# A change to a kernel

A Trainium2 kernel in Tile. Each change is traced through the code before it is run; then its result is given, and at the end why.

## The inputs

From the reference program:

~~~python
D_MODEL = 1024
BATCH = 1
SEQ = 1024
DEPTH = 1
CTX_LEN = 256
GRID_W = 64
A_HEADS = 4
A_DK = 128
A_DV = 128
A_KW = A_HEADS * A_DK
A_VW = A_HEADS * A_DV
A_CHUNK = 64
B_GROUPS = 4
B_GW = 128
B_W = B_GROUPS * B_GW
B_CHUNK = 2 * GRID_W
D_FF = -(-8 * D_MODEL // (3 * 256)) * 256
N_MOD = 6
EPS = 1e-6
CTX_STATE_COLS = 2 * A_KW + A_VW
SPLIT_IDX = (A_KW, 2 * A_KW, 2 * A_KW + A_VW, 3 * A_KW + A_VW, 3 * A_KW + 2 * A_VW,
             3 * A_KW + 2 * A_VW + B_W, 3 * A_KW + 2 * A_VW + 2 * B_W,
             3 * A_KW + 2 * A_VW + 2 * B_W + D_MODEL)
IN_COLS = 3 * A_KW + 2 * A_VW + 2 * B_W + 2 * D_MODEL
kernel_name = 'hybrid_hgrn2_chunkmlp_dit_block'
_drawn_inputs = setup_inputs
def setup_inputs(seed: int = 0) -> dict:
    key = jax.random.key(seed)
    ks = jax.random.split(key, 21)
    nrm = lambda k, shape, s: jax.random.normal(k, shape, jnp.float32) * s
    return {
        'x': nrm(ks[0], (BATCH, SEQ, D_MODEL), 1.0),
        'c': nrm(ks[1], (BATCH, D_MODEL), 1.0),
        'ctx': nrm(ks[2], (BATCH, CTX_LEN, D_MODEL), 1.0),
        'c_ctx': nrm(ks[3], (D_MODEL,), 1.0),
        'w_mod': nrm(ks[4], (DEPTH, D_MODEL, N_MOD * D_MODEL), 0.5 * D_MODEL ** -0.5),
        'b_mod': nrm(ks[5], (DEPTH, N_MOD * D_MODEL), 0.01),
        'g_mix': 1.0 + nrm(ks[6], (DEPTH, D_MODEL), 0.1),
        'g_ffn': 1.0 + nrm(ks[7], (DEPTH, D_MODEL), 0.1),
        'w_in': nrm(ks[8], (DEPTH, D_MODEL, IN_COLS), D_MODEL ** -0.5),
        'lb_gamma': nrm(ks[9], (DEPTH + 1, 2, A_KW), 0.5),
        'g_norm_a': 1.0 + nrm(ks[10], (DEPTH, A_DV), 0.1),
        'ln_v_g': 1.0 + nrm(ks[11], (DEPTH, B_W), 0.1),
        'ln_v_b': nrm(ks[12], (DEPTH, B_W), 0.02),
        'w_s': nrm(ks[13], (DEPTH, B_GROUPS, B_CHUNK, B_CHUNK), 0.5 * B_CHUNK ** -0.5),
        'b_s': 1.0 + nrm(ks[14], (DEPTH, B_GROUPS, B_CHUNK), 0.1),
        'w_pa': nrm(ks[15], (DEPTH, A_VW, D_MODEL), A_VW ** -0.5),
        'w_pb': nrm(ks[16], (DEPTH, B_W, D_MODEL), B_W ** -0.5),
        'w_o': nrm(ks[17], (DEPTH, D_MODEL, D_MODEL), D_MODEL ** -0.5),
        'w_up': nrm(ks[18], (DEPTH, D_MODEL, 2 * D_FF), D_MODEL ** -0.5),
        'w_down': nrm(ks[19], (DEPTH, D_FF, D_MODEL), D_FF ** -0.5),
        'g_final': 1.0 + nrm(ks[20], (D_MODEL,), 0.1),
    }
def setup_inputs(seed=0):
    import zlib
    import numpy as np
    out = dict(_drawn_inputs(seed))
    spreads = {}
    factors = {'ctx': 21.605,
     'c_ctx': 8.0,
     'b_mod': 5.243,
     'g_norm_a': 4.447,
     'ln_v_g': 8.0,
     'ln_v_b': 61.009,
     'b_s': 4.914}
    for name, (base, spread) in spreads.items():
        noise = np.random.default_rng([zlib.crc32(name.encode()), seed]).standard_normal(out[name].shape)
        drawn = base * np.exp(spread * noise) if base else spread * noise
        out[name] = __import__('jax').numpy.asarray(drawn.astype(out[name].dtype))
    for name, factor in factors.items():
        out[name] = (out[name] * factor).astype(out[name].dtype)
    return out
~~~

## The kernel

This version passes the check below.

~~~python
from contextlib import ExitStack
import concourse.bass as bass
import concourse.tile as tile
from concourse import mybir
from concourse.masks import make_identity
from concourse._compat import with_exitstack
F32 = mybir.dt.float32
F32R = mybir.dt.float32r
U8 = mybir.dt.uint8
AF = mybir.ActivationFunctionType
ALU = mybir.AluOpType
PSUM = bass.MemoryType.PSUM
DRAM = bass.MemoryType.DRAM
P = 128
D = 1024
KT = D // P
T = 1024
TT = T // P
HALF = 512
CTX = 256
NH = 4
CH = 64
NP = T // P
DFF = 2816
NFF = DFF // P
EPS = 1e-6
COL = dict(ff=0, fb=512, i=1024, q=1536, og=2048, u=2560, v=3072, ga=3584, gb=4608)
C_C, C_X, C_GM, C_GF, C_LB, C_GN, C_BM, NROW = 0, 8, 16, 24, 32, 48, 49, 97
NS = 31
LAST = 3
H0, H1 = slice(0, HALF), slice(HALF, T)
HS = (H0, H1)
def blk(i):
    return slice(i * P, (i + 1) * P)
@with_exitstack
def block_kernel(ctx: ExitStack, tc: tile.TileContext,
                 x, c, ctxt, c_ctx, w_mod, b_mod, g_mix, g_ffn, w_in, lb_gamma, g_norm_a,
                 ln_v_g, ln_v_b, w_s, b_s, w_pa, w_pb, w_o, w_up, w_down, g_final, out):
    nc = tc.nc
    act, dve, pool, pe = nc.scalar, nc.vector, nc.gpsimd, nc.tensor
    load, store = nc.sync.dma_start, nc.scalar.dma_start
    x, ctxt, out = x[0], ctxt[0], out[0]
    w_mod, w_in, w_pa, w_pb, w_o, w_up, w_down = (
        w[0] for w in (w_mod, w_in, w_pa, w_pb, w_o, w_up, w_down))
    const = ctx.enter_context(tc.tile_pool(name="const", bufs=1))
    small = ctx.enter_context(tc.tile_pool(name="small", bufs=4))
    wp = ctx.enter_context(tc.tile_pool(name="wp", bufs=1))
    slots = ctx.enter_context(tc.tile_pool(name="slots", bufs=NS))
    dram = ctx.enter_context(tc.tile_pool(name="dram", bufs=1, space=DRAM))
    acc = ctx.enter_context(tc.tile_pool(name="acc", bufs=4, space=PSUM))
    aux = ctx.enter_context(tc.tile_pool(name="aux", bufs=2, space=PSUM))
    aux2 = ctx.enter_context(tc.tile_pool(name="aux2", bufs=2, space=PSUM))
    def slot(name, shape=(P, T), dtype=F32):
        return slots.tile(list(shape), dtype, name=name, tag="s", bufs=NS)
    def op_slot(name):
        return slot(name, (P, 2, HALF), F32R)
    def raw_(name="raw"):
        return wp.tile([P, T], F32, name=name, tag="raw", bufs=4)
    def ev_(name="ev"):
        return wp.tile([P, HALF], F32, name=name, tag="ev", bufs=8)
    def gl_(name="gl"):
        return wp.tile([P, HALF], F32, name=name, tag="gl", bufs=4)
    def psum(name="acc"):
        return acc.tile([P, HALF], F32, name=name, tag="acc")
    def psx(name="aux"):
        return aux.tile([P, HALF], F32, name=name, tag="aux")
    def psy(name="aux2"):
        return aux2.tile([P, HALF], F32, name=name, tag="aux2")
    def split_into(o, v, hi_eng=act, lo_eng=dve):
        n = v.shape[-1]
        h, l = o[:, 0, :n], o[:, 1, :n]
        (act.copy if hi_eng is act else hi_eng.tensor_copy)(h, v)
        lo_eng.tensor_tensor(l, v, h.bitcast(F32), op=ALU.subtract)
        return o
    def wop(v, lo_eng=dve):
        return split_into(wp.tile([P, 2, HALF], F32R, name="op", tag="op", bufs=7), v, lo_eng=lo_eng)
    def load_cols(w, c0, kt):
        raw = raw_()[:, :kt * P]
        load(out=raw.rearrange("p (k n) -> p k n", n=P),
             in_=w[:, c0:c0 + P].rearrange("(k p) n -> p k n", p=P))
        return raw
    def load_cols2(w, c0, kt):
        raw = raw_()[:, :kt * P]
        return raw, load(out=raw.rearrange("p (k n) -> p k n", n=P),
                         in_=w[:, c0:c0 + P].rearrange("(k p) n -> p k n", p=P))
    def load_rows(w, k2, c0):
        raw = raw_()
        load(out=raw.rearrange("p (k n) -> p k n", n=HALF),
             in_=w[k2 * 256:(k2 + 1) * 256, c0:c0 + HALF].rearrange("(k p) n -> p k n", p=P))
        return raw
    def mm3(ps, lhs, rhs, first, last, cont=False):
        lh, ll = lhs
        rh, rl = rhs
        pe.matmul(ps, lh, rh, start=first, stop=False, skip_group_check=cont)
        pe.matmul(ps, lh, rl, start=False, stop=False, skip_group_check=cont)
        pe.matmul(ps, ll, rh, start=False, stop=last, skip_group_check=cont)
    def hl(o, s=slice(None)):
        return o[:, 0, s], o[:, 1, s]
    def row_step(w, c0, k2, srcs, banks, lo_eng=dve):
        raw = load_rows(w, k2, c0)
        for j in range(2):
            k = 2 * k2 + j
            o = wop(raw[:, HS[j]], lo_eng)
            for src, ps in zip(srcs, banks):
                mm3(ps, src(k), hl(o), k == 0, k == KT - 1)
    def row_section(w, c0, srcs, banks, evac, lo_eng=dve):
        for k2 in range(KT // 2):
            row_step(w, c0, k2, srcs, banks, lo_eng)
        for n, ps in enumerate(banks):
            evac(n, ps)
    def strassen(ra, rb, ops, kh):
        n = kh * P
        a11, a12, a21, a22 = ra[:, :n], ra[:, n:2 * n], rb[:, :n], rb[:, n:2 * n]
        def st():
            return wp.tile([P, HALF], F32, name="st", tag="st", bufs=4)[:, :n]
        def prod(ps, a, name, first, cont):
            o = wop(a)
            for k in range(kh):
                mm3(ps, hl(o, blk(k)), hl(ops[name][k]), first and k == 0, k == kh - 1, cont)
        s1, s2, s3, s4 = (st() for _ in range(4))
        X, Y, Z, W = (psum() for _ in range(4))
        prod(X, a11, "B11", True, False)
        m1 = ev_("m1")
        act.copy(m1, X)
        pool.tensor_tensor(s1, a21, a22, op=ALU.add)
        pool.tensor_tensor(s2, s1, a11, op=ALU.subtract)
        prod(Y, s2, "T2", True, False)
        dve.tensor_tensor(m1, Y, m1, op=ALU.add)
        prod(Z, s1, "T1", True, False)
        m5 = ev_("m5")
        act.copy(m5, Z)
        pool.tensor_tensor(s3, a11, a21, op=ALU.subtract)
        prod(W, s3, "T3", True, False)
        u3 = ev_("u3")
        dve.tensor_tensor(u3, W, m1, op=ALU.add)
        prod(X, a12, "B21", False, True)
        pool.tensor_tensor(s4, a12, s2, op=ALU.subtract)
        prod(Z, s4, "B22", False, True)
        c12 = ev_("c12")
        dve.tensor_tensor(c12, Z, m1, op=ALU.add)
        pool.tensor_tensor(u3, u3, m5, op=ALU.add)
        prod(W, a22, "T4", False, True)
        dve.tensor_tensor(m1, W, m1, op=ALU.add)
        return X, c12, m1, u3
    def combine(x11, x12, x21, x22, k, ops):
        t1 = ev_("t1")
        dve.tensor_tensor(t1, x12, x11, op=ALU.subtract)
        t3 = ev_("t3")
        pool.tensor_tensor(t3, x22, x12, op=ALU.subtract)
        t2, t4 = x22, x12
        dve.tensor_tensor(t2, x22, t1, op=ALU.subtract)
        dve.tensor_tensor(t4, x21, t2, op=ALU.subtract)
        for nm, v in (("T2", t2), ("T1", t1), ("T3", t3), ("T4", t4)):
            ops[nm][k] = split_into(op_slot(nm), v)
    def new_ops():
        return {nm: [None] * 4 for nm in ("B11", "B12", "B21", "B22", "T1", "T2", "T3", "T4")}
    ident = const.tile([P, P], F32, name="ident")
    make_identity(nc, ident)
    ones = const.tile([P, P], F32, name="ones")
    dve.memset(ones, 1.0)
    epsc = const.tile([P, 1], F32, name="epsc")
    dve.memset(epsc, EPS)
    cols = const.tile([P, NROW], F32, name="cols")
    sc = const.tile([P, KT, 2], F32, name="sc")
    lb = const.tile([P, 8], F32, name="lb")
    oml = const.tile([P, 8], F32, name="oml")
    noml = const.tile([P, 8], F32, name="noml")
    modc = const.tile([P, 6, KT], F32, name="modc")
    A1 = const.tile([P, KT, 2], F32, name="A1")
    B1 = const.tile([P, KT, 2], F32, name="B1")
    bm1 = const.tile([P, KT], F32, name="bm1")
    A2 = const.tile([P, KT], F32, name="A2")
    mask_f = const.tile([P, P], U8, name="mask_f")
    mask_b = const.tile([P, P], U8, name="mask_b")
    def dtile(name, shape=(P, T)):
        return dram.tile(list(shape), F32, name=name)
    pd = {(nm, j): dtile(f"{nm}{j}") for nm, n in (("ff", 4), ("fb", 4), ("q", 4), ("og", 4), ("u", 4),
                                                   ("ga", 8), ("gb", 8)) for j in range(n)}
    Id = [dtile(f"Id{t}", (P, HALF)) for t in range(TT)]
    Vd = [dtile(f"Vd{t}", (P, HALF)) for t in range(TT)]
    PBd = [dtile(f"PBd{m}") for m in range(KT)]
    X1d = [dtile(f"X1d{t}") for t in range(TT)]
    Gd = [dtile(f"Gd{m}") for m in range(NFF)]
    rows = slot("rows")[:, :P]
    r = lambda ap, pat, **k: ap.rearrange(pat, **k)
    load(out=rows[C_C:C_C + 8], in_=r(c, "a (k p) -> (a k) p", p=P))
    load(out=rows[C_X:C_X + 8], in_=r(c_ctx, "(k p) -> k p", p=P))
    load(out=rows[C_GM:C_GM + 8], in_=r(g_mix, "a (k p) -> (a k) p", p=P))
    load(out=rows[C_GF:C_GF + 8], in_=r(g_ffn, "a (k p) -> (a k) p", p=P))
    load(out=rows[C_LB:C_LB + 16], in_=r(lb_gamma, "l d (h p) -> (l d h) p", p=P))
    load(out=rows[C_GN:C_GN + 1], in_=g_norm_a)
    load(out=rows[C_BM:C_BM + 48], in_=r(b_mod, "a (k p) -> (a k) p", p=P))
    gate0 = [None]
    def load_mod(f):
        ts = []
        for j in range(2):
            w_ = slot("wm")
            gate0[0] = load(out=w_.rearrange("p (k n) -> p k n", n=P),
                 in_=w_mod[:, j * D + f * P:j * D + (f + 1) * P].rearrange("(k p) n -> p k n", p=P))
            ts.append(w_)
        return ts
    xt = [slot(f"xt{t}") for t in range(TT)]
    wm = [load_mod(0)]
    for t in range(4):
        load(out=xt[t], in_=x[blk(t), :])
    wm.append(load_mod(1))
    for t in range(4, TT):
        load(out=xt[t], in_=x[blk(t), :])
    pt = psx()
    pe.transpose(pt[:, :NROW], rows[:NROW, :], ident[:NROW, :NROW])
    dve.tensor_copy(cols, pt[:, :NROW])
    for j, base in ((0, C_C), (1, C_X)):
        act.activation(sc[:, :, j], cols[:, base:base + 8], AF.Silu)
    dve.tensor_scalar(bm1, cols[:, C_BM + 8:C_BM + 16], 1.0, None, op0=ALU.add)
    def rms(z, o, junk):
        ss = small.tile([P, 1], F32, name="ss")
        act.activation(junk, z, AF.Square, accum_out=ss)
        rs = small.tile([P, 1], F32, name="rs")
        act.activation(rs, ss, AF.Sqrt, scale=1.0 / D, bias=epsc)
        dve.reciprocal(rs, rs)
        if o is not None:
            dve.tensor_scalar(o, z, rs, None, op0=ALU.mult)
        return rs
    def columns(j, f, sh, scl):
        ps = psx()
        pe.matmul(ps[:, 0:1], sh, ones[:, 0:1], start=True, stop=True)
        pe.matmul(ps[:, 1:2], scl, ones[:, 0:1], start=True, stop=True)
        dve.tensor_scalar(B1[:, f, j:j + 1], ps[:, 0:1], cols[:, C_BM + f:C_BM + f + 1], None, op0=ALU.add)
        dve.tensor_scalar(A1[:, f, j:j + 1], ps[:, 1:2], bm1[:, f:f + 1], cols[:, C_GM + f:C_GM + f + 1],
                          op0=ALU.add, op1=ALU.mult)
    def mods(f):
        ws = wm[f] if f < 2 else load_mod(f)
        a = [wp.tile([P, HALF], F32, name="acm", tag="st", bufs=4)[:, :P] for _ in range(2)]
        for j in range(2):
            for k in range(KT):
                rk = ws[j][:, blk(k)]
                if k == 0:
                    dve.tensor_scalar(a[j], rk, sc[:, k, 0:1], None, op0=ALU.mult)
                else:
                    dve.scalar_tensor_tensor(a[j], rk, sc[:, k, 0:1], a[j], op0=ALU.mult, op1=ALU.add)
        columns(0, f, a[0], a[1])
    def to_features(src, f, a, b, z):
        ps = psx()
        for i, s in enumerate(src):
            pe.transpose(ps[:, blk(i)], s[:, blk(f)], ident)
        act.activation(z, ps[:, :len(src) * P], AF.Identity, scale=a, bias=b)
    H = new_ops()
    def lat(t):
        s = blk(t % 4)
        half = t // 4
        return lambda k: hl(H[("B11", "B12", "B21", "B22")[2 * (k // 4) + half]][k % 4], s)
    def save_rows(dst):
        def ev(n, ps):
            e = ev_()
            act.copy(e, ps)
            store(out=dst[n], in_=e)
        return ev
    junk = slot("junk")
    banks = [psum() for _ in range(4)] + [psy() for _ in range(2)]
    for k2 in range(KT // 2):
        for f in (2 * k2, 2 * k2 + 1):
            mods(f)
            for h_ in range(2):
                if f == 0:
                    for t in range(4 * h_, 4 * h_ + 4):
                        rms(xt[t], xt[t], junk)
                z = ev_("hf")
                to_features(xt[4 * h_:4 * h_ + 4], f, A1[:, f, 0:1], B1[:, f, 0:1], z)
                nm = ("B11", "B12", "B21", "B22")[2 * (f // 4) + h_]
                H[nm][f % 4] = split_into(op_slot(nm), z)
        row_step(w_in, COL["i"], k2, [lat(t) for t in range(6)], banks, pool)
    for t in range(6):
        save_rows(Id)(t, banks[t])
    row_section(w_in, COL["i"], [lat(6), lat(7)], [psum(), psum()], lambda n, ps: save_rows(Id)(6 + n, ps), pool)
    ax = []
    for j in range(2):
        a = slot("ax")
        for k in range(KT):
            raw = slot("rawm")
            with tc.issue_after(gate0[0].ins):
                load(out=raw, in_=w_mod[blk(k), j * D:(j + 1) * D])
            if k == 0:
                dve.tensor_scalar(a, raw, sc[:, k, 1:2], None, op0=ALU.mult)
            else:
                dve.scalar_tensor_tensor(a, raw, sc[:, k, 1:2], a, op0=ALU.mult, op1=ALU.add)
        ax.append(a)
    lnr = slot("lnr", (P, 2, HALF))
    with tc.issue_after(gate0[0].ins):
        load(out=lnr[:, 0, :], in_=ln_v_g.broadcast_to([P, HALF]))
        load(out=lnr[:, 1, :], in_=ln_v_b.broadcast_to([P, HALF]))
    def vrow(t, ps):
        v_ = ev_("v")
        act.activation(v_, ps, AF.Gelu_apprx_tanh)
        bst = small.tile([P, 6], F32, name="bst")
        dve.bn_stats(bst, v_)
        mv = small.tile([P, 2], F32, name="mv")
        dve.bn_aggr(mv, bst)
        rs = small.tile([P, 1], F32, name="rs")
        act.activation(rs, mv[:, 1:2], AF.Sqrt, bias=epsc)
        dve.reciprocal(rs, rs)
        dve.tensor_scalar(v_, v_, mv[:, 0:1], rs, op0=ALU.subtract, op1=ALU.mult)
        pool.tensor_tensor(v_, v_, lnr[:, 0, :], op=ALU.mult)
        pool.tensor_tensor(v_, v_, lnr[:, 1, :], op=ALU.add)
        store(out=Vd[t], in_=v_)
    def v_part(g):
        row_section(w_in, COL["v"], [lat(t) for t in range(4 * g, 4 * g + 4)], [psum() for _ in range(4)],
                    lambda n, ps: vrow(4 * g + n, ps), pool)
    v_part(0)
    for f in range(KT):
        columns(1, f, ax[0][:, blk(f)], ax[1][:, blk(f)])
    ct = [slot(f"ct{t}") for t in range(2)]
    for t, z in enumerate(ct):
        with tc.issue_after(gate0[0].ins):
            load(out=z, in_=ctxt[blk(t), :])
        rms(z, z, junk)
    HC = [slot("hc", (P, 2, HALF), F32R) for _ in range(KT // 2)]
    for f in range(KT):
        z = ev_("hf")[:, :CTX]
        to_features(ct, f, A1[:, f, 1:2], B1[:, f, 1:2], z)
        s = slice((f % 2) * CTX, (f % 2 + 1) * CTX)
        act.copy(HC[f // 2][:, 0, s], z)
        dve.tensor_tensor(HC[f // 2][:, 1, s], z, HC[f // 2][:, 0, s].bitcast(F32), op=ALU.subtract)
    def con(t):
        return lambda k: hl(HC[k // 2], slice((k % 2) * CTX + t * P, (k % 2) * CTX + (t + 1) * P))
    g0, g1 = cols[:, C_LB:C_LB + 8], cols[:, C_LB + 8:C_LB + 16]
    mx = small.tile([P, 8], F32, name="mx")
    e0 = small.tile([P, 8], F32, name="e0")
    e1 = small.tile([P, 8], F32, name="e1")
    dve.tensor_tensor(mx, g0, g1, op=ALU.max)
    dve.tensor_tensor(e0, g0, mx, op=ALU.subtract)
    dve.tensor_tensor(e1, g1, mx, op=ALU.subtract)
    act.activation(e0, e0, AF.Exp)
    act.activation(e1, e1, AF.Exp)
    dve.tensor_tensor(e1, e0, e1, op=ALU.add)
    dve.reciprocal(e1, e1)
    dve.tensor_tensor(lb, e0, e1, op=ALU.mult)
    dve.tensor_scalar(oml, lb, -1.0, 1.0, op0=ALU.mult, op1=ALU.add)
    dve.tensor_scalar(noml, oml, -1.0, None, op0=ALU.mult)
    tris = slot("tris")
    tri, lowf, lowb = (tris[:, blk(i)] for i in range(3))
    def triangle(dst, cm, pat, op):
        pool.memset(dst, 1.0)
        pool.affine_select(out=dst, in_=dst, pattern=[[pat, P]], compare_op=op, fill=0.0,
                           base=0, channel_multiplier=cm)
    triangle(tri, -1, 1, ALU.is_ge)
    dve.tensor_copy(mask_f, tri)
    triangle(tri, 1, -1, ALU.is_ge)
    dve.tensor_copy(mask_b, tri)
    triangle(lowf, 1, -1, ALU.is_gt)
    triangle(lowb, -1, 1, ALU.is_gt)
    sctx = slot("sctx", (P, 8, P))
    IC = slot("IC", (P, 2, HALF))
    row_section(w_in, COL["i"], [con(0), con(1)], [psum(), psum()], lambda n, ps: act.copy(IC[:, n, :], ps), pool)
    for dr, nm in ((0, "ff"), (1, "fb")):
        lbo = slot("lbo", (P, 2, HALF))
        dg = ev_("dg")
        for h in range(NH):
            dve.tensor_scalar(dg[:, blk(h)], ident, lb[:, dr * 4 + h:dr * 4 + h + 1], None, op0=ALU.mult)
        ps = psx()
        pe.matmul(ps, ones, dg, start=True, stop=True)
        dve.tensor_copy(lbo[:, 0, :], ps)
        dve.tensor_scalar(lbo[:, 1, :], lbo[:, 0, :], -1.0, 1.0, op0=ALU.mult, op1=ALU.add)
        SG, LG = slot("SG", (P, 2, HALF)), slot("LG", (P, 2, HALF))
        row_section(w_in, COL[nm], [con(0), con(1)], [psum(), psum()],
                    lambda n, ps: act.activation(SG[:, n, :], ps, AF.Sigmoid), pool)
        for t in range(2):
            s_ = SG[:, t, :]
            dve.tensor_tensor(s_, s_, lbo[:, 1, :], op=ALU.mult)
            dve.tensor_tensor(s_, s_, lbo[:, 0, :], op=ALU.add)
            act.activation(LG[:, t, :], s_, AF.Ln)
            dve.tensor_scalar(s_, s_, -1.0, 1.0, op0=ALU.mult, op1=ALU.add)
        low = lowf if dr == 0 else lowb
        for t in range(2):
            ps = psx()
            more = t == dr
            pe.matmul(ps, low, LG[:, t, :], start=True, stop=not more)
            if more:
                pe.matmul(ps, ones, LG[:, 1 - t, :], start=False, stop=True)
            ew = ev_("ew")
            act.activation(ew, ps, AF.Exp)
            dve.tensor_tensor(SG[:, t, :], SG[:, t, :], ew, op=ALU.mult)
        ps = psx()
        for h in range(NH):
            for t in range(2):
                pe.matmul(ps[:, blk(h)], SG[:, t, blk(h)], IC[:, t, blk(h)], start=t == 0, stop=t == 1)
        dve.tensor_copy(sctx[:, dr * 4:dr * 4 + 4, :].rearrange("p h n -> p (h n)"), ps)
    v_part(1)
    for k in range(4):
        xs = []
        for n, nm in enumerate(("B11", "B12", "B21", "B22")):
            z = ev_("xs")
            (pool if n % 2 else dve).tensor_tensor(z, H[nm][k][:, 0, :].bitcast(F32), H[nm][k][:, 1, :].bitcast(F32),
                                                   op=ALU.add)
            xs.append(z)
        combine(xs[0], xs[1], xs[2], xs[3], k, H)
    def modulation(j, dst=None):
        a = slot("moda")
        for k in range(KT):
            raw = raw_()
            load(out=raw, in_=w_mod[blk(k), j * D:(j + 1) * D])
            if k == 0:
                dve.tensor_scalar(a, raw, sc[:, k, 0:1], None, op0=ALU.mult)
            else:
                dve.scalar_tensor_tensor(a, raw, sc[:, k, 0:1], a, op0=ALU.mult, op1=ALU.add)
        if dst is not None:
            load(out=dst, in_=b_mod[:, j * D:(j + 1) * D].broadcast_to([P, D]))
            for s in HS:
                ps = psx()
                pe.matmul(ps, ones, a[:, s], start=True, stop=True)
                dve.tensor_tensor(dst[:, s], ps, dst[:, s], op=ALU.add)
        else:
            ps = psx()
            for f in range(KT):
                pe.matmul(ps[:, f:f + 1], a[:, blk(f)], ones[:, 0:1], start=True, stop=True)
            dve.tensor_tensor(modc[:, j, :], ps[:, :KT], cols[:, C_BM + j * 8:C_BM + j * 8 + 8], op=ALU.add)
    PAIRS = [(("ff", h), AF.Sigmoid, ("fb", h), AF.Sigmoid) for h in range(NH)]
    PAIRS += [(("q", h), AF.Copy, ("og", h), AF.Silu) for h in range(NH)]
    PAIRS += [(("u", g), AF.Gelu_apprx_tanh, ("u", g + 1), AF.Gelu_apprx_tanh) for g in (0, 2)]
    PAIRS += [(("ga", m), AF.Sigmoid, ("gb", m), AF.Sigmoid) for m in range(KT)]
    for n, (ka, fa, kb, fb) in enumerate(PAIRS):
        ra = load_cols(w_in, COL[ka[0]] + ka[1] * P, KT)
        rb, gate1 = load_cols2(w_in, COL[kb[0]] + kb[1] * P, KT)
        X, c12, c21, c22 = strassen(ra, rb, H, 4)
        e = ev_()
        act.activation(e, X, fa)
        store(out=pd[ka][:, H0], in_=e)
        for key, fn, s, z in ((ka, fa, H1, c12), (kb, fb, H0, c21), (kb, fb, H1, c22)):
            if fn != AF.Copy:
                act.activation(z, z, fn)
            store(out=pd[key][:, s], in_=z)
        if n in (11, 13):
            modulation({11: 3, 13: 4}[n])
    dve.scalar_tensor_tensor(A2, modc[:, 4, :], 1.0, cols[:, C_GF:C_GF + 8], op0=ALU.add, op1=ALU.mult)
    sg4 = slot("sg4", (P, 2, HALF))
    wsr, wsT = sg4[:, 0, :], sg4[:, 1, :]
    bsb = slot("bsb")[:, :HALF]
    with tc.issue_after(gate1.ins):
        load(out=wsr.rearrange("p (g s) -> p g s", s=P), in_=w_s[0].rearrange("g t s -> t g s"))
        load(out=bsb, in_=b_s.rearrange("a g t -> a (g t)").broadcast_to([P, HALF]))
    ps = psx()
    for g in range(4):
        pe.transpose(ps[:, blk(g)], wsr[:, blk(g)], ident)
    dve.tensor_copy(wsT, ps)
    V = [slot("V", (P, 2, HALF)) for _ in range(4)]
    for t in range(TT):
        load(out=V[t // 2][:, t % 2, :], in_=Vd[t])
    OB = [[None] * 4 for _ in range(2)]
    for g in range(4):
        u = slot("u")
        load(out=u, in_=pd["u", g])
        for h_ in range(2):
            pm = psx()
            for n in range(4):
                t = 4 * h_ + n
                pe.matmul(pm[:, blk(n)], V[t // 2][:, t % 2, blk(g)], wsT[:, blk(g)], start=True, stop=True)
            mb = ev_("mb")
            dve.tensor_tensor(mb.rearrange("p (n t) -> p n t", t=P), pm.rearrange("p (n t) -> p n t", t=P),
                              bsb[:, blk(g)].unsqueeze(1).broadcast_to([P, 4, P]), op=ALU.add)
            pool.tensor_tensor(mb, mb, u[:, HS[h_]], op=ALU.mult)
            OB[h_][g] = split_into(op_slot("OB"), mb)
    def branch(w, m, src, gate, fin):
        o = wop(load_cols(w, m * P, 4))
        for h_ in range(2):
            g_ = gl_("g")
            load(out=g_, in_=pd[gate, m][:, HS[h_]])
            ps = psum()
            for k in range(4):
                mm3(ps, hl(o, blk(k)), hl(src[h_][k]), k == 0, k == 3)
            dve.tensor_tensor(g_, ps, g_, op=ALU.mult)
            fin(h_, g_)
    for m in range(KT):
        branch(w_pb, m, OB, "gb", lambda h_, g_: store(out=PBd[m][:, HS[h_]], in_=g_))
    rmask = slot("rmask")
    dve.memset(rmask, 1.0)
    dve.memset(rmask.rearrange("p (c t) -> p c t", t=CH)[:, :, 0:1], 0.0)
    scT = [slot(f"scT{d}", (P, NP, P)) for d in range(2)]
    for d in range(2):
        dve.memset(scT[d], 0.0)
    I = [slot("I", (P, 2, HALF)) for _ in range(4)]
    for t in range(TT):
        load(out=I[t // 2][:, t % 2, :], in_=Id[t])
    c3 = lambda a: a.rearrange("p (c t) -> p c t", t=CH)
    p4 = lambda a: a.rearrange("p (c j t) -> p c j t", j=2, t=CH)
    def gates(h, dr, sg, q):
        j = dr * 4 + h
        B = slot("B")
        act.activation(B, sg, AF.Ln, scale=oml[:, j:j + 1], bias=lb[:, j:j + 1])
        dve.tensor_scalar(sg, sg, noml[:, j:j + 1], oml[:, j:j + 1], op0=ALU.mult, op1=ALU.add)
        if dr == 0:
            dve.tensor_tensor_scan(B, rmask, B, 0.0, op0=ALU.mult, op1=ALU.add)
        else:
            dve.tensor_tensor_scan(B[:, ::-1], rmask, B[:, ::-1], 0.0, op0=ALU.mult, op1=ALU.add)
        last = CH - 1 if dr == 0 else 0
        bl = small.tile([P, 16], F32, name="bl")
        dve.tensor_copy(bl, c3(B)[:, :, last])
        E = small.tile([P, 8, 2], F32, name="E")
        act.activation(E.rearrange("p c j -> p (c j)"), bl, AF.Exp, scale=0.5)
        dve.scalar_tensor_tensor(c3(B), bl.unsqueeze(2).broadcast_to([P, 16, CH]), -0.5, c3(B),
                                 op0=ALU.mult, op1=ALU.add)
        qin = slot("qin")
        act.activation(qin, B, AF.Exp)
        act.activation(B, B, AF.Exp, scale=-1.0)
        dve.tensor_tensor(qin, qin, q, op=ALU.mult)
        kin = sg
        dve.tensor_tensor(kin, B, sg, op=ALU.mult)
        a, b = (0, 1) if dr == 0 else (1, 0)
        G, H_, X, Dk = (small.tile([P, 8, 2], F32, name=n) for n in ("G", "H", "X", "Dk"))
        Ap = small.tile([P, 8], F32, name="Ap", bufs=3)
        dve.tensor_tensor(Dk, E, E, op=ALU.mult)
        dve.memset(X, 1.0)
        dve.tensor_tensor(X[:, :, a], E[:, :, a], E[:, :, b], op=ALU.mult)
        dve.tensor_tensor(Ap, X[:, :, a], X[:, :, a], op=ALU.mult)
        dve.tensor_copy(G[:, :, a], E[:, :, a])
        dve.tensor_tensor(G[:, :, b], E[:, :, b], Dk[:, :, a], op=ALU.mult)
        dve.tensor_copy(H_[:, :, b], E[:, :, b])
        dve.tensor_tensor(H_[:, :, a], E[:, :, a], Dk[:, :, b], op=ALU.mult)
        kx, kd, qd = slot("kx"), slot("kd"), B
        bc = lambda w_: w_.unsqueeze(3).broadcast_to([P, 8, 2, CH])
        dve.tensor_tensor(p4(kx), p4(kin), bc(X), op=ALU.mult)
        pool.tensor_tensor(p4(kd), p4(kin), bc(H_), op=ALU.mult)
        pool.tensor_tensor(p4(qd), p4(qin), bc(G), op=ALU.mult)
        return qin, kin, kx, kd, qd, Ap
    def scores(dr, qin, kin, kx):
        m = mask_f if dr == 0 else mask_b
        for g in range(2):
            ps = psy()
            for pp in range(4):
                pr = g * 4 + pp
                for j in range(2):
                    t0 = pr * P + j * CH
                    pe.matmul(ps[:, pp * P + j * CH:pp * P + (j + 1) * CH],
                              (kin if j == dr else kx)[:, blk(pr)], qin[:, t0:t0 + CH], start=True, stop=True)
            dve.copy_predicated(scT[dr][:, g * 4:g * 4 + 4, :],
                                m.unsqueeze(1).broadcast_to([P, 4, P]),
                                ps.rearrange("p (c t) -> p c t", t=P))
    def states(h, dr, kd, Ap):
        order = list(range(NP)) if dr == 0 else list(range(NP))[::-1]
        S = slot("S", (P, NP, P))
        act.copy(S[:, order[0], :], sctx[:, dr * 4 + h, :])
        for g in range(2):
            prs = order[g * 4:g * 4 + 4][:4 if g == 0 else 3]
            ps = psx()
            for n, pr in enumerate(prs):
                pe.transpose(ps[:, blk(n)], kd[:, blk(pr)], ident)
            kdT = ev_("kdT")
            act.copy(kdT[:, :len(prs) * P], ps[:, :len(prs) * P])
            pd_ = psx()
            for n, pr in enumerate(prs):
                pe.matmul(pd_[:, blk(n)], kdT[:, blk(n)], I[pr // 2][:, pr % 2, blk(h)], start=True, stop=True)
            for n, pr in enumerate(prs):
                dve.scalar_tensor_tensor(S[:, order[g * 4 + n + 1], :], S[:, pr, :], Ap[:, pr:pr + 1],
                                         pd_[:, blk(n)], op0=ALU.mult, op1=ALU.add)
        return S
    OA = [[None] * 4 for _ in range(2)]
    for h in range(NH):
        sgf, sgb, q = slot("sg"), slot("sg"), slot("q")
        load(out=sgf, in_=pd["ff", h])
        load(out=q, in_=pd["q", h])
        load(out=sgb, in_=pd["fb", h])
        qin, kin, kx, kd, qdf, Ap = gates(h, 0, sgf, q)
        scores(0, qin, kin, kx)
        Sf = states(h, 0, kd, Ap)
        qin, kin, kx, kd, qdb, Ap = gates(h, 1, sgb, q)
        scores(1, qin, kin, kx)
        Sb = states(h, 1, kd, Ap)
        scs = slot("scs")
        pool.tensor_tensor(scs.rearrange("p (c t) -> p c t", t=P), scT[0], scT[1], op=ALU.add)
        so = slot("so")
        last_load = load(out=so, in_=pd["og", h])
        for g in range(2):
            s = HS[g]
            po = psum()
            for pp in range(4):
                pr = g * 4 + pp
                pe.matmul(po[:, blk(pp)], I[pr // 2][:, pr % 2, blk(h)], scs[:, blk(pr)], start=True, stop=False)
                pe.matmul(po[:, blk(pp)], Sf[:, pr, :], qdf[:, blk(pr)], start=False, stop=False)
                pe.matmul(po[:, blk(pp)], Sb[:, pr, :], qdb[:, blk(pr)], start=False, stop=True)
            osb, osq = ev_("osb"), ev_("osq")
            dve.tensor_copy(osb, po)
            act.activation(osq, po, AF.Square)
            pr_ = psx()
            pe.matmul(pr_, ones, osq, start=True, stop=True)
            act.activation(osq, pr_, AF.Ln, scale=1.0 / P, bias=epsc)
            act.activation(osq, osq, AF.Exp, scale=-0.5)
            dve.scalar_tensor_tensor(osb, osb, cols[:, C_GN:C_GN + 1], osq, op0=ALU.mult, op1=ALU.mult)
            pool.tensor_tensor(osb, osb, so[:, s], op=ALU.mult)
            OA[g][h] = split_into(op_slot("OA"), osb)
    m2 = slot("m2")
    modulation(2, m2)
    M = [[None] * KT for _ in range(2)]
    for m in range(KT):
        def fin(h_, g_):
            b_ = gl_("pb")
            load(out=b_, in_=PBd[m][:, HS[h_]])
            pool.tensor_tensor(g_, g_, b_, op=ALU.add)
            M[h_][m] = split_into(op_slot("M"), g_)
        branch(w_pa, m, OA, "ga", fin)
    G = new_ops()
    F0 = []
    for h_ in range(2):
        X1 = [slot("X1") for _ in range(4)]
        with tc.issue_after(last_load.ins):
            for n in range(4):
                load(out=X1[n], in_=x[blk(4 * h_ + n), :])
        for ch in range(2):
            def ev(n, ps):
                tm = ev_("tm")
                dve.tensor_tensor(tm, ps, m2[:, HS[ch]], op=ALU.mult)
                pool.tensor_tensor(X1[n][:, HS[ch]], X1[n][:, HS[ch]], tm, op=ALU.add)
            row_section(w_o, ch * HALF, [lambda k, n=n: hl(M[h_][k], blk(n)) for n in range(4)],
                        [psum() for _ in range(4)], ev)
        xr = []
        for n in range(4):
            z = slot("xr")
            rms(X1[n], z, z)
            xr.append(z)
            store(out=X1d[4 * h_ + n], in_=X1[n])
        for k in range(4):
            if h_ == 0:
                fz = slot("F0", (P, 2, HALF))
                zs = [fz[:, 0, :], fz[:, 1, :]]
                F0.append(zs)
            else:
                zs = [ev_("z12"), ev_("z22")]
            for j, f in enumerate((k, k + 4)):
                to_features(xr, f, A2[:, f:f + 1], modc[:, 3, f:f + 1], zs[j])
            if h_ == 0:
                G["B11"][k] = split_into(op_slot("B11"), zs[0])
                G["B21"][k] = split_into(op_slot("B21"), zs[1])
            else:
                G["B22"][k] = split_into(op_slot("B22"), zs[1])
                combine(F0[k][0], zs[0], F0[k][1], zs[1], k, G)
    for m in range(NFF):
        ra = load_cols(w_up, m * P, KT)
        rb = load_cols(w_up, DFF + m * P, KT)
        X, c12, c21, c22 = strassen(ra, rb, G, 4)
        e = ev_()
        act.activation(e, X, AF.Silu)
        dve.tensor_tensor(e, e, c21, op=ALU.mult)
        store(out=Gd[m][:, H0], in_=e)
        act.activation(c12, c12, AF.Silu)
        pool.tensor_tensor(c12, c12, c22, op=ALU.mult)
        store(out=Gd[m][:, H1], in_=c12)
        if m == 2:
            m5 = slot("m5")
            modulation(5, m5)
    for h_ in range(2):
        X1 = [slot("X1") for _ in range(4)]
        for n in range(4):
            load(out=X1[n], in_=X1d[4 * h_ + n])
        if h_ == 0:
            gfin = slot("gfin")
            load(out=gfin, in_=g_final.unsqueeze(0).broadcast_to([P, D]))
        banks = [[psum(), psum()], [psum(), psum()], [psx(), psx()], [psy(), psy()]]
        held = []
        for k in range(NFF):
            gr = wp.tile([P, HALF], F32, name="gr", tag="st", bufs=4)
            load(out=gr, in_=Gd[k][:, HS[h_]])
            go = split_into(op_slot("go"), gr)
            raw = raw_()
            load(out=raw, in_=w_down[blk(k), :])
            ws = [wop(raw[:, s]) if k < NFF - LAST else split_into(op_slot("wd"), raw[:, s]) for s in HS]
            if k < NFF - LAST:
                for n in range(4):
                    for ch in range(2):
                        mm3(banks[n][ch], hl(go, blk(n)), hl(ws[ch]), k == 0, False)
            else:
                held.append((go, ws))
        for n in range(4):
            t = 4 * h_ + n
            for ch in range(2):
                for i, (go, ws) in enumerate(held):
                    mm3(banks[n][ch], hl(go, blk(n)), hl(ws[ch]), False, i == LAST - 1)
                tm = ev_("tm")
                dve.tensor_tensor(tm, banks[n][ch], m5[:, HS[ch]], op=ALU.mult)
                dve.tensor_tensor(X1[n][:, HS[ch]], X1[n][:, HS[ch]], tm, op=ALU.add)
            z = slot("fin")
            rs = rms(X1[n], None, z)
            dve.scalar_tensor_tensor(z, X1[n], rs, gfin, op0=ALU.mult, op1=ALU.mult)
            store(out=out[blk(t), :], in_=z)
_INS = ['x', 'c', 'ctx', 'c_ctx', 'w_mod', 'b_mod', 'g_mix', 'g_ffn', 'w_in', 'lb_gamma', 'g_norm_a',
        'ln_v_g', 'ln_v_b', 'w_s', 'b_s', 'w_pa', 'w_pb', 'w_o', 'w_up', 'w_down', 'g_final']
_OUTS = [((1, 1024, 1024), 'float32')]
def kernel(**inputs):
    import numpy as _np
    import concourse.bacc as _bacc
    import concourse.tile as _tile
    from concourse import mybir as _mybir
    from concourse.bass_utils import run_bass_kernel_spmd as _run
    nc = _bacc.Bacc("TRN2", target_bir_lowering=False, num_devices=1)
    arrays, args = {}, []
    for name in _INS:
        a = _np.ascontiguousarray(inputs[name])
        arrays[f"in_{name}_dram"] = a
        args.append(nc.dram_tensor(f"in_{name}_dram", a.shape, _mybir.dt.from_np(a.dtype), kind="ExternalInput").ap())
    for i, (shape, dtype) in enumerate(_OUTS):
        dt = _mybir.dt.from_np(_np.dtype(dtype))
        args.append(nc.dram_tensor(f"out_{i}_dram", shape, dt, kind="ExternalOutput").ap())
    with _tile.TileContext(nc) as tc:
        block_kernel(tc, *args)
    r = _run(nc, [arrays], core_ids=[0])
    got = tuple(r.results[0][f"out_{i}_dram"] for i in range(len(_OUTS)))
    return got[0]
~~~

## The check

Each version is built for the chip and then run in the instruction-level simulator with its race detector on. The run must end, and the outputs must be finite and agree with the reference within bounds. A version can fail by a data race, a semaphore race, a deadlock, NaN or inf, wrong values, a read of memory that it has not written, or a refusal by the build. The simulator fills memory that was never written with NaN and refuses most reads of bytes that still belong to an earlier tile. Tile gives a tile its slot at its first write; tiles of one tag take their slots in the order in which the code first writes them, while other ready work may be reordered; a deadlock over slots is found when the kernel is built.

## Change 1, to the kernel above

~~~diff
--- before.py
+++ after.py
@@ -26,7 +26,7 @@
 EPS = 1e-6
 COL = dict(ff=0, fb=512, i=1024, q=1536, og=2048, u=2560, v=3072, ga=3584, gb=4608)
 C_C, C_X, C_GM, C_GF, C_LB, C_GN, C_BM, NROW = 0, 8, 16, 24, 32, 48, 49, 97
-NS = 31
+NS = 25
 LAST = 3
 H0, H1 = slice(0, HALF), slice(HALF, T)
 HS = (H0, H1)
@@ -194,7 +194,7 @@
     def load_mod(f):
         ts = []
         for j in range(2):
-            w_ = slot("wm")
+            w_ = wp.tile([P, T], F32, name="wm", tag="wm", bufs=6)
             gate0[0] = load(out=w_.rearrange("p (k n) -> p k n", n=P),
                  in_=w_mod[:, j * D + f * P:j * D + (f + 1) * P].rearrange("(k p) n -> p k n", p=P))
             ts.append(w_)
~~~

### Trace

1. Hunk 1 alters `NS = 31` to `NS = 25`: the `slots` pool, tag "s", drops from 31 to 25 buffers of 4096 bytes per partition. Hunk 2 moves the `load_mod` weight tiles from tag "s" to a new tag "wm" of pool `wp`, six buffers of [P, 1024] F32. No PSUM bank, index or semaphore is written directly.

2. Space. Before, 31 × 4096 = 126976 bytes. After, 25 × 4096 + 6 × 4096 = 126976 bytes. The growth is zero, so allocation is not where this version differs.

3. Hunk 2, the new tag. Does a third generation of "wm" find a buffer? `wm = [load_mod(0)]` and `wm.append(load_mod(1))` take four of the six. At f=2, `load_mod(f)` takes buffers 5 and 6. At f=3 it needs two more; the f=0 pair was last read by the `mods(0)` DVE chain, which needs no later wm tile. At f=7 the f=4 pair is likewise finished. The shape and dtype match the old tile, and the DMA writes all 1024 columns before `ws[j][:, blk(k)]` reads them. Closed.

4. Do the loads gated by `tc.issue_after(gate0[0].ins)` still come after the last wm load? `gate0[0]` is reassigned on each load, and ends as the f=7, j=1 load, traced before the gated ones. That edge does not depend on the tag. Closed.

5. Hunk 1, first phase on tag "s". Tiles in code order: `rows` 1, `xt` 8, `junk` 1, then `H` filled as B11, B12, B21, B22 with four each, 16. Once `rows` has been transposed into `cols`, the peak is 8 + 1 + 16 = 25. That just fits.

6. Context phase. After `xt` dies: H 16, `junk`, `lnr`, two `ax`, giving 20, with `rawm` rotating through the rest. After `columns(1, ...)` the `ax` pair dies; `ct` 2 and `HC` 4 give at most 24. Closed.

7. Direction loop, dr=0. H 16, `lnr` 1 (needed by `v_part(1)`), HC 4 (needed by "fb"), `tris` 1, `IC` 1, `lbo` 1, `SG` 1 total 25 when `act.activation(LG[:, t, :], s_, AF.Ln)` makes its first write. Is that 26th tile a certain stop? The t=1 reads of `lbo` depend on SG only, so ready work may run first and free `lbo`. This point is tight but not certain. At dr=1 HC is finished before the `SG` write, so there is room.

8. `combine`, four trips. Each writes T2[k], T1[k], T3[k], T4[k] through `split_into(op_slot(nm), v)`. Live beforehand: 16 H tiles and `sctx`, 17; `sctx` holds context states for `states(h, dr, ...)`, far later. Trip k=0: B12[0] is read into `xs` and has no later reader, so 17 - 1 + 4 = 20. Trip k=1: 20 - 1 + 4 = 23. Trip k=2: 23 - 1 + 4 = 26, one above 25.

9. Can anything free a slot? The k=3 `xs` reads could run early and release B12[3], which lets trip 2 finish at exactly 25. Trip k=3 then needs four more: 25 + 4 = 29, with 25 buffers.

10. Can any of the other tiles die before those four writes? `strassen` calls `prod` with "B11", "T2", "T1", "T3", "B21", "B22", "T4": seven names, four tiles each, 28. Each `prod` loops `for k in range(kh)` with kh=4, and the 16 `PAIRS` all read the same tiles. A tile such as B11[0] is released only after the sixteenth pair, whose "T2" product needs T2[3]. T2[3] waits for a slot that only those pairs' completion would release. `sctx` is released only by `states`, which copies it into `S`, a tile of tag "s" first written after T2[3] in code order. That is a closed cycle, whatever order ready work takes.

11. Later places. The FFN repeats it: G also keeps seven names × 4 = 28 tiles for all 22 `strassen` trips, again above 25. The old limit of 31 held 28 + `sctx` + `moda` = 30.

12. Weighing. Step 7 is schedule-dependent; steps 8 to 10 hold on every schedule. Data and PSUM accesses are otherwise unaltered, and the space total is equal. The forecast is a slot deadlock, found while the kernel is built, no later than the T tiles of `combine` at k=3.

Verdict before the run: it deadlocks (chance of passing: 2 in 100).

### Result

The version deadlocked.

~~~text
DeadlockException: Deadlock detected!
Tile X_5465 (needed by I-5469, InstMemset from kernel.py::510) is waiting for a slot of tag 'X' (without tag= or offset=, a tile's tag is its name) of pool 'small' (bufs=4); all of that tag's slots are held by X_5009, X_5092, X_5237, X_5320.
Tile raw_2356 (needed by I-2357, InstDMACopy from kernel.py::79) is waiting for a slot of tag 'raw' (without tag= or offset=, a tile's tag is its name) of pool 'wp' (bufs=4); all of that tag's slots are held by raw_2074, raw_2076, raw_2215, raw_2217.
Tile acc_2082 (needed by I-2089, InstMatmult from kernel.py::94) is waiting for a slot of tag 'acc' (without tag= or offset=, a tile's tag is its name) of pool 'acc' (bufs=4); all of that tag's slots are held by acc_1941, acc_1942, acc_1943, acc_1944.
Tile T2_1921 (needed by I-1922, InstTensorCopy from kernel.py::72) is waiting for a slot of tag 's' of pool 'slots' (bufs=25); all of that tag's slots are held by B11_288, B11_355, B11_446, B11_493, B21_584, B21_631, B21_722, B21_769, B22_594, B22_641, B22_732, B22_779, T1_1846, T1_1872, T1_1898, T2_1843, T2_1869, T2_1895, T3_1849, T3_1875, T3_1901, T4_1852, T4_1878, T4_1904, sctx_1309.
Tile op_2121 (needed by I-2122, InstTensorCopy from kernel.py::72) is waiting for a slot of tag 'op' (without tag= or offset=, a tile's tag is its name) of pool 'wp' (bufs=7); all of that tag's slots are held by op_1964, op_1980, op_1998, op_2031, op_2049, op_2086, op_2105.
Tile st_2220 (needed by I-2245, InstTensorTensor from kernel.py::126) is waiting for a slot of tag 'st' (without tag= or offset=, a tile's tag is its name) of pool 'wp' (bufs=4); all of that tag's slots are held by st_2078, st_2080, st_2081, st_2219.
If the tiles on a line above must be live at the same time, raise bufs= for their tag or give some of them another tag.
  line 699, in kernel: with _tile.TileContext(nc) as tc:
~~~

## Why change 1 failed

Another version passed the same check. Against the failing version:

~~~diff
--- before.py
+++ after.py
@@ -26,7 +26,7 @@
 EPS = 1e-6
 COL = dict(ff=0, fb=512, i=1024, q=1536, og=2048, u=2560, v=3072, ga=3584, gb=4608)
 C_C, C_X, C_GM, C_GF, C_LB, C_GN, C_BM, NROW = 0, 8, 16, 24, 32, 48, 49, 97
-NS = 25
+NS = 31
 LAST = 3
 H0, H1 = slice(0, HALF), slice(HALF, T)
 HS = (H0, H1)
@@ -194,7 +194,7 @@
     def load_mod(f):
         ts = []
         for j in range(2):
-            w_ = wp.tile([P, T], F32, name="wm", tag="wm", bufs=6)
+            w_ = slot("wm")
             gate0[0] = load(out=w_.rearrange("p (k n) -> p k n", n=P),
                  in_=w_mod[:, j * D + f * P:j * D + (f + 1) * P].rearrange("(k p) n -> p k n", p=P))
             ts.append(w_)
@@ -696,7 +696,7 @@
     for i, (shape, dtype) in enumerate(_OUTS):
         dt = _mybir.dt.from_np(_np.dtype(dtype))
         args.append(nc.dram_tensor(f"out_{i}_dram", shape, dt, kind="ExternalOutput").ap())
-    with _tile.TileContext(nc) as tc:
+    with _tile.TileContext(nc, schedule_with_timeline_sim=True) as tc:
         block_kernel(tc, *args)
     r = _run(nc, [arrays], core_ids=[0])
     got = tuple(r.results[0][f"out_{i}_dram"] for i in range(len(_OUTS)))
~~~

The fault is `NS = 25`. In `combine`, each of the four trips writes four tiles through `ops[nm][k] = split_into(op_slot(nm), v)`. The sixteen H tiles stay in use except B12, whose last readers are the `xs` reads, and `sctx` lives until `states`. When all four B12 tiles have gone and three trips are done, the holders are B11 4, B21 4, B22 4, T1 to T4 three each, and `sctx`: 12 + 12 + 1 = 25. That is exactly the list the message prints.

The fourth trip's `T2_1921` finds no slot. The B tiles are read by `prod` in every `strassen` pair, and each pair's T2 product needs that fourth T2 tile, so none can be released. The waits on `acc`, `op`, `st`, `raw` and `X` likely follow from the stalled pairs.

The deciding rule comes from the code and the message: a tag must have as many slots as tiles live together, here 28 operands plus `sctx`, 29. The repair restores `NS = 31`, which cures it, and puts `wm` back in tag "s", so the space matches the earlier kernel. In that kernel 28 + `sctx` + `moda` = 30 fits. The passing version also adds `schedule_with_timeline_sim=True`; that argument changes no slot count, the earlier kernel passed without it, and no order of work fits 29 live tiles into 25 slots.

On a chip. The build stops while the instructions are being ordered, so no program exists and nothing reaches a chip.

The trace in hindsight. The forecast was right. Steps 8 to 10 decided it, and the message confirms their account: the blocked tile is the T2 of trip k=3, and the 25 holders are those step 9 allows once B12[3] is released early. Two counts in the trace are wrong, though neither changes the forecast. Step 10 speaks of 16 `PAIRS` and a sixteenth pair, but the list holds 4 + 4 + 2 + 8 = 18, so the B and T tiles are held until the eighteenth. Step 5's peak of 25 is only an upper bound: the last H tiles are written after the last transposes that read `xt`, so the eight `xt` tiles and all sixteen H tiles need not be live together. The result settles the doubt in step 7: the build got past the `LG` write, since T tiles of three later trips hold slots and `LG` is not among the waiters. Step 11's second shortage, 28 G tiles in the FFN against 25, was not reached; the passing version does not have it, with 31 slots for 28 + `m5` + `moda` = 30.

To carry over. When a shared tag's `bufs` is cut and one group of tiles is moved to its own tag, count the tiles live together in every later phase that uses the shared tag, not just the phase the moved tiles came from.
